# Sum-of-squares placement in spare PSUM columns, and finer-grained handover of the last tile, at the start of each feed-forward block

A Trainium2 kernel in raw Bass, reviewed for correctness before it was run.

## The reference

~~~python
import jax, jax.numpy as jnp
from jax import lax
import numpy as np
D_MODEL = 1024
BATCH = 1
SEQ = 1024
DEPTH = 2
DEC_BATCH = 8
DEC_SEQ = 1
PAST_LEN = 2048
PAGE_SIZE = 128
N_MIXERS = 2
N_ATTN_LAYERS = (DEPTH + 1) // 2
N_CONV_LAYERS = DEPTH // 2
N_HEADS = 16
HEAD_DIM = D_MODEL // N_HEADS
CONV_WIDTH = 3
D_FF = -(-8 * D_MODEL // (3 * 256)) * 256
Q_BLOCK = 128
RMS_EPS = 1e-6
FORGET_BIAS_INIT = 3.0
NEG_INF = -1e30
kernel_name = "fox_shortconv_hybrid_step"
def rmsnorm(x, g):
    xf = x.astype(jnp.float32)
    y = xf * lax.rsqrt(jnp.mean(xf * xf, axis=-1, keepdims=True) + RMS_EPS)
    return (y * g.astype(jnp.float32)).astype(x.dtype)
def swiglu(x, w_in, w_out):
    g, u = jnp.split(x @ w_in, 2, axis=-1)
    return (jax.nn.silu(g) * u) @ w_out
def fox_project(h, w_qkvf, b_f):
    B, T, _ = h.shape
    proj = h @ w_qkvf
    q, k, v, f = jnp.split(proj, [D_MODEL, 2 * D_MODEL, 3 * D_MODEL], axis=-1)
    q = q.reshape(B, T, N_HEADS, HEAD_DIM)
    k = k.reshape(B, T, N_HEADS, HEAD_DIM)
    v = v.reshape(B, T, N_HEADS, HEAD_DIM)
    logf = jax.nn.log_sigmoid((f + b_f).astype(jnp.float32))
    return q, k, v, logf
def fox_attend(q, cum_q, q_pos, k, v, cum_kT, k_pos):
    s = jnp.einsum('bqhd,bkhd->bhqk', q, k).astype(jnp.float32) * (HEAD_DIM ** -0.5)
    s = s + jnp.transpose(cum_q, (0, 2, 1))[..., None] - cum_kT[:, :, None, :]
    mask = k_pos[None, :] <= q_pos[:, None]
    s = jnp.where(mask[None, None], s, NEG_INF)
    p = jax.nn.softmax(s, axis=-1)
    return jnp.einsum('bhqk,bkhd->bqhd', p.astype(v.dtype), v)
def fox_prompt(q, k, v, logf):
    B, S, H, Dh = q.shape
    cum = jnp.cumsum(logf, axis=1)
    cum_kT = jnp.transpose(cum, (0, 2, 1))
    nb = S // Q_BLOCK
    qb = jnp.transpose(q.reshape(B, nb, Q_BLOCK, H, Dh), (1, 0, 2, 3, 4))
    cb = jnp.transpose(cum.reshape(B, nb, Q_BLOCK, H), (1, 0, 2, 3))
    starts = jnp.arange(nb, dtype=jnp.int32) * Q_BLOCK
    k_pos = jnp.arange(S, dtype=jnp.int32)
    def block(args):
        q_i, c_i, s0 = args
        q_pos = s0 + jnp.arange(Q_BLOCK, dtype=jnp.int32)
        return fox_attend(q_i, c_i, q_pos, k, v, cum_kT, k_pos)
    o = lax.map(block, (qb, cb, starts))
    return jnp.transpose(o, (1, 0, 2, 3, 4)).reshape(B, S, H * Dh)
def fox_sample(q, k, v, logf, ck, cv, clogf, page_table):
    DB, T, H, Dh = q.shape
    n_pages = page_table.shape[1]
    past = n_pages * PAGE_SIZE
    k_past = ck[page_table].reshape(DB, past, H, Dh)
    v_past = cv[page_table].reshape(DB, past, H, Dh)
    lf_past = clogf[page_table].reshape(DB, past, H).astype(jnp.float32)
    cum_past = jnp.cumsum(lf_past, axis=1)
    cum_new = cum_past[:, -1:] + jnp.cumsum(logf, axis=1)
    k_all = jnp.concatenate([k_past, k.astype(k_past.dtype)], axis=1)
    v_all = jnp.concatenate([v_past, v.astype(v_past.dtype)], axis=1)
    cum_kT = jnp.transpose(jnp.concatenate([cum_past, cum_new], axis=1), (0, 2, 1))
    q_pos = past + jnp.arange(T, dtype=jnp.int32)
    k_pos = jnp.arange(past + T, dtype=jnp.int32)
    o = fox_attend(q, cum_new, q_pos, k_all, v_all, cum_kT, k_pos)
    return o.reshape(DB, T, H * Dh)
def short_conv_mixer(h, prev, w_in, conv_k, w_out):
    T = h.shape[1]
    b, c, u = jnp.split(h @ w_in, 3, axis=-1)
    cu = c * u
    buf = jnp.concatenate([prev.astype(cu.dtype), cu], axis=1)
    y = conv_k[0] * buf[:, 0:T]
    for j in range(1, CONV_WIDTH):
        y = y + conv_k[j] * buf[:, j:j + T]
    return (b * y) @ w_out, buf[:, -(CONV_WIDTH - 1):]
def setup_inputs(seed: int = 0) -> dict:
    key = jax.random.key(seed)
    ks = jax.random.split(key, 24)
    n_pages = PAST_LEN // PAGE_SIZE
    n_used = DEC_BATCH * n_pages
    n_pool = n_used + (n_used + 3) // 4
    f32 = jnp.float32
    nrm = lambda k, shape, scale: jax.random.normal(k, shape, f32) * scale
    page_table = jax.random.permutation(ks[6], n_pool)[:n_used].reshape(DEC_BATCH, n_pages).astype(jnp.int32)
    return {
        "x_prompt": nrm(ks[0], (BATCH, SEQ, D_MODEL), 1.0),
        "x_sample": nrm(ks[1], (DEC_BATCH, DEC_SEQ, D_MODEL), 1.0),
        "cache_k": nrm(ks[2], (N_ATTN_LAYERS, n_pool, PAGE_SIZE, N_HEADS, HEAD_DIM), 1.0),
        "cache_v": nrm(ks[3], (N_ATTN_LAYERS, n_pool, PAGE_SIZE, N_HEADS, HEAD_DIM), 1.0),
        "cache_logf": jax.nn.log_sigmoid(FORGET_BIAS_INIT + nrm(ks[4], (N_ATTN_LAYERS, n_pool, PAGE_SIZE, N_HEADS), 1.0)),
        "state_conv": nrm(ks[5], (N_CONV_LAYERS, DEC_BATCH, CONV_WIDTH - 1, D_MODEL), 1.0),
        "page_table": page_table,
        "norm_mix": 1.0 + nrm(ks[7], (DEPTH, D_MODEL), 0.02),
        "norm_ffn": 1.0 + nrm(ks[8], (DEPTH, D_MODEL), 0.02),
        "w_ffn_in": nrm(ks[9], (DEPTH, D_MODEL, 2 * D_FF), D_MODEL ** -0.5),
        "w_ffn_out": nrm(ks[10], (DEPTH, D_FF, D_MODEL), D_FF ** -0.5),
        "norm_final": 1.0 + nrm(ks[11], (D_MODEL,), 0.02),
        "attn_w_qkvf": nrm(ks[12], (N_ATTN_LAYERS, D_MODEL, 3 * D_MODEL + N_HEADS), D_MODEL ** -0.5),
        "attn_b_f": FORGET_BIAS_INIT + nrm(ks[13], (N_ATTN_LAYERS, N_HEADS), 0.1),
        "attn_w_o": nrm(ks[14], (N_ATTN_LAYERS, D_MODEL, D_MODEL), D_MODEL ** -0.5),
        "conv_w_in": nrm(ks[15], (N_CONV_LAYERS, D_MODEL, 3 * D_MODEL), D_MODEL ** -0.5),
        "conv_kernel": nrm(ks[16], (N_CONV_LAYERS, CONV_WIDTH, D_MODEL), CONV_WIDTH ** -0.5),
        "conv_w_out": nrm(ks[17], (N_CONV_LAYERS, D_MODEL, D_MODEL), D_MODEL ** -0.5),
    }
def reference(x_prompt, x_sample, cache_k, cache_v, cache_logf, state_conv, page_table,
              norm_mix, norm_ffn, w_ffn_in, w_ffn_out, norm_final,
              attn_w_qkvf, attn_b_f, attn_w_o, conv_w_in, conv_kernel, conv_w_out):
    yp, ys = x_prompt, x_sample
    kp_l, vp_l, lp_l, ks_l, vs_l, ls_l, cp_l, cs_l = [], [], [], [], [], [], [], []
    for i in range(DEPTH):
        hp = rmsnorm(yp, norm_mix[i])
        hs = rmsnorm(ys, norm_mix[i])
        li = i // N_MIXERS
        if i % N_MIXERS == 0:
            qp, kp, vp, lfp = fox_project(hp, attn_w_qkvf[li], attn_b_f[li])
            qs, ks_, vs_, lfs = fox_project(hs, attn_w_qkvf[li], attn_b_f[li])
            mp = fox_prompt(qp, kp, vp, lfp) @ attn_w_o[li]
            ms = fox_sample(qs, ks_, vs_, lfs, cache_k[li], cache_v[li], cache_logf[li], page_table) @ attn_w_o[li]
            kp_l.append(kp); vp_l.append(vp); lp_l.append(lfp)
            ks_l.append(ks_); vs_l.append(vs_); ls_l.append(lfs)
        else:
            zeros_prev = jnp.zeros((yp.shape[0], CONV_WIDTH - 1, D_MODEL), yp.dtype)
            mp, cpn = short_conv_mixer(hp, zeros_prev, conv_w_in[li], conv_kernel[li], conv_w_out[li])
            ms, csn = short_conv_mixer(hs, state_conv[li], conv_w_in[li], conv_kernel[li], conv_w_out[li])
            cp_l.append(cpn); cs_l.append(csn)
        yp = yp + mp
        ys = ys + ms
        yp = yp + swiglu(rmsnorm(yp, norm_ffn[i]), w_ffn_in[i], w_ffn_out[i])
        ys = ys + swiglu(rmsnorm(ys, norm_ffn[i]), w_ffn_in[i], w_ffn_out[i])
    y_prompt = rmsnorm(yp, norm_final)
    y_sample = rmsnorm(ys, norm_final)
    return (y_prompt, y_sample,
            jnp.stack(kp_l), jnp.stack(vp_l), jnp.stack(lp_l),
            jnp.stack(ks_l), jnp.stack(vs_l), jnp.stack(ls_l),
            jnp.stack(cp_l), jnp.stack(cs_l))
_drawn_inputs = setup_inputs
def setup_inputs(seed=0):
    import zlib
    import numpy as np
    out = dict(_drawn_inputs(seed))
    spreads = {}
    factors = {}
    for name, (base, spread) in spreads.items():
        noise = np.random.default_rng([zlib.crc32(name.encode()), seed]).standard_normal(out[name].shape)
        drawn = base * np.exp(spread * noise) if base else spread * noise
        out[name] = __import__('jax').numpy.asarray(drawn.astype(out[name].dtype))
    for name, factor in factors.items():
        out[name] = (out[name] * factor).astype(out[name].dtype)
    return out
~~~

## The kernel before

This version passed the check below.

Parts that the change does not touch are left out, as marked.

~~~python
from contextlib import ExitStack, contextmanager
import concourse.bass as bass
from concourse import mybir
F32 = mybir.dt.float32
F32R = mybir.dt.float32r
BF16 = mybir.dt.bfloat16
I32 = mybir.dt.int32
ALU = mybir.AluOpType
ACT = mybir.ActivationFunctionType
X_AXIS = mybir.AxisListType.X
P = 128
NEG_INF = -1e30
RMS_EPS = 1e-6
class Count:
    def __init__(self, semaphore, step=1):
        self.sem, self.step, self.value, self.ups = semaphore, step, 0, 0
    def up(self):
        self.value = self.value + self.step
        self.ups += 1
        return self.value
@contextmanager
def counted_loop(engine, start, end, per):
# ... lines 23 to 37 left out
):
    _, S, D = x_prompt.shape
    NSEQ = x_sample.shape[0]
    _, POOL, PAGE, H, DH = cache_k.shape
    NPG = page_table.shape[1]
    DFF = w_ffn_out.shape[1]
    T = S + NSEQ
    KT = D // P
    TT = S // P
    NB = 3
    TB = T // NB
    BANK = 512
    NPAIR = H // 2
    QS = DH ** -0.5
    NPAGES = NSEQ * NPG
    KSLOT, VSLOT = 3, 3
    HID = DFF // P
    HN, HK = T // 2, KT // 2
    COMBO = [1, 0, 3, 2, 5, 6, 4]
    PAIRBANK = [0, 1, 2, 3, 0, 2, 3]
    FIRST_HI, FIRST, STEADY = [0, 1, 3, 2, 4, 5, 6], [0, 1, 2, 3, 4, 5, 6], [0, 1, 3, 4, 2, 5, 6]
    FIRST_SUMS, STEADY_SUMS = [1, 3, 2, 5], [1, 2, 3, 5]
    PASS = [range(0, 2), range(2, 8)]
    MSEQ = [0, 4, 1, 5, 2, 6, 3, 7]
    UNITS = [(7, 0), (7, 1), (6, 0), (6, 1), (5, 0), (5, 1), (4, 0), (4, 1), (3, 0), (2, 0), (1, 0), (0, 0)]
    BLOCKS = [(3, 0), (3, 1), (3, 2), (3, 3), (2, 0), (2, 1), (2, 2), (1, 0), (1, 1), (0, 0)]
    NSLOT, NUNIT, NBLK, TURN = 15, 12, 10, 5
    FILL = [[4, 6, 6, 5, 5, 2, 2, 2, 2, 2, 2, 2, 2, 3, 3]] * 6
    FILL += [[4, 6, 6, 5, 5, 2, 2, 2, 2, 2, 2, 2, 2, 1, 1], [4, 4, 4] + [0] * 12]
    TURN_V = [2] * 7 + [3]
    BASE, PACE = 8, 14
    KEYS = [2, 2, 3, 4, 4, 5, 6, 6, 7, 8, 8, 9, 10, 10, 11, 12]
    VALS = [4, 5, 5, 6, 7, 7, 8, 8, 9, 9, 10, 11, 11, 12, 12, 13]
    FRONT_KEYS = 6
    KEY_AT = [-1] * FRONT_KEYS + [0, 0, 1, 2, 2, 3, 4, 4, 5, 6]
    KEY_AT += [BASE + PACE * (b - 1) + g for b in range(1, NSEQ) for g in KEYS]
    NPROJ = 3 * KT
    VAL_AT = [-1] * (2 * KT) + [0, 1, 2, 3, 4, 5, 6, 7]
    VAL_AT += [BASE + PACE * b + g for b in range(NSEQ) for g in VALS]
    LAST_OF = {3: 3, 2: 6, 1: 8, 0: 9}
# ... lines 78 to 92 left out
    x_spill = nc.dram_tensor("x_spill", [KT, P, T], F32, kind="Internal").ap()
    o_spill = nc.dram_tensor("o_spill", [KT, P, S], F32, kind="Internal").ap()
    q_spill = nc.dram_tensor("q_spill", [NSEQ, D], F32, kind="Internal").ap()
# ... lines 96 to 98 left out
    with ctx:
        def sb(name, shape, dt, stack=ctx):
            return stack.enter_context(nc.sbuf_tensor(name, shape, dt))
        def sem(name):
            return ctx.enter_context(nc.semaphore(name))
        PS = ctx.enter_context(nc.psum_tensor("PS", [P, 8 * BANK], F32))
        def group(s):
            return PS[:, 3 * s * BANK:3 * (s + 1) * BANK].rearrange("p (b n) -> p b n", b=NB)[:, :, 0:TB]
        def bank(n, a=0, b=BANK):
            return PS[:, n * BANK + a:n * BANK + b]
        def ring(m):
            return [(NB * m + b) % 8 for b in range(NB)]
        def ring_parts(m):
            at, first = 0, ring(m)[0]
            while at < NB:
                n = min(NB - at, 8 - (first + at) % 8)
                yield at, (first + at) % 8, n
                at += n
        def blocks(ap):
            return ap.rearrange("p (b n) -> p b n", b=NB)
        RS_FIRST, RS_TAIL = 3 * BANK + 400, 5 * BANK + 400
        with ExitStack() as over:
            y_tok = sb("y_tok", [P, TT, D], F32, over)
            y_smp = sb("y_smp", [NSEQ, D], F32, over)
        with ExitStack() as alias:
            a_f32 = sb("a_f32", [P, 2 * KT * T - 2 * T], F32, alias)
            f01 = sb("f01", [P, 2 * T], F32, alias)
            sb("below_w", [P, 5 * KT * P], F32, alias)
            w5f = sb("w5f", [P, KT, P], F32, alias)
            rinv_w = sb("rinv_w", [P, T], F32R, alias)
        f0, f1 = f01[:, 0:T], f01[:, T:2 * T]
        a_all = sb("a_all", [P, 2 * KT * T], F32R)
        a_hi = a_all[:, 0:KT * T].rearrange("p (k t) -> p k t", t=T)
        a_lo = a_all[:, KT * T:2 * KT * T].rearrange("p (k t) -> p k t", t=T)
        c_hi = a_all[:, 0:7 * HK * HN].rearrange("p (k c n) -> p k c n", c=7, k=HK)
        raw = [sb(f"raw{s}", [P, KT, P], F32) for s in range(2)]
        w_hi = [sb(f"w_hi{s}", [P, KT, P], F32R) for s in range(2)]
        w_lo = [sb(f"w_lo{s}", [P, KT, P], F32R) for s in range(2)]
        rinv = sb("rinv", [P, T], F32)
        ident = sb("ident", [P, P], F32)
        ones = sb("ones", [P, P], F32)
        vecs = sb("vecs", [P, KT, 24], F32)
        o_smp = sb("o_smp", [P, KT, NSEQ], F32)
# ... lines 142 to 229 left out
        cf = c_f32[:, :, :, :].rearrange("p k c n -> p (k c n)")
        def tiles(flat, at, n):
            return flat[:, at:at + n * T].rearrange("p (k t) -> p k t", t=T)
        HEAVY = (3 * 7 + 3) * HN
# ... lines 234 to 248 left out
        wx_lo = wb[:, 4 * T + KT * P:4 * T + 2 * KT * P].rearrange("p (k n) -> p k n", n=P)
        def four(flat, at):
            return flat[:, at:at + HK * P].rearrange("p (k n) -> p k n", n=P)
        W_AT = [8 * T] + [4 * T + 2 * HK * P * c for c in range(4)]
# ... lines 253 to 259 left out
        ROWS = [TT, 7, 6, 5, 4, 0, 1, 2, 3]
        ROWBANK = [1, 0, 2, 3]
# ... lines 262 to 410 left out
        NORMS = dict(mix0=0, mix1=1, ffn0=2, ffn1=3, final=4)
        TAP = 5
        PREV = 8
        S_OUT, S_SUM, S_MAX, S_SPREAD = 0, 256, 272, 400
        HQ = H // 4
# ... lines 416 to 424 left out
        LAST = NPAIR - 1
        RAW1 = [KT, KT + HID + 1 + 3 * KT // 2 + KT]
        MM = [[w_count(3 * NPAIR - 1 - s) + KT + l * (4 * (HID - 1) + 3 * KT // 2 + KT) for s in range(2)] for l in range(2)]
        B_TILES = [KT + 1, KT + 1 + HID + 1 + KT]
# ... lines 429 to 629 left out
        def _(gp):
# ... lines 631 to 664 left out
            gp.memset(zt[:, :], 0.0)
            gp.memset(gone[:, :], 1.0).then_inc(sqa, KT)
            gp.wait_ge(cst, 7)
            gp.tensor_scalar(negd[:, :], sel_id[:, 0:NSEQ], -1.0, -NEG_INF, ALU.add, ALU.mult).then_inc(mfd, 1)
# ... lines 669 to 680 left out
            sums = Count(sqa)
            def add_squares(total, tile, first=False):
                gp.wait_ge(sqr, sq.up())
                if not first:
                    gp.wait_ge(sqa, sums.value)
                gp.tensor_tensor(total, total, tile, ALU.add).then_inc(sqa, 1)
                sums.up()
            def low_q(n):
# ... lines 689 to 712 left out
            def sample_scores(b):
# ... lines 714 to 716 left out
                bias = s_bias[:, :, b * NPG:(b + 1) * NPG].rearrange("p h g -> p g h")
                gp.tensor_tensor(z[:, 0:NPG, :], s_raw[:, :, :], bias, ALU.add).then_inc(zad, 1)
            def multiply_for(slot):
                for n in range(NPAGES):
# ... lines 721 to 772 left out
            def empty_sum(z3):
                gp.wait_ge(rs, rsc.up())
                then(gp.memset(z3, 0.0))
            def first_lows(l):
                jj = HID * l
                at = {c: n + 1 for n, c in enumerate(FIRST_HI)}
                A11, A12, A21, A22 = raw[0][:, 0:HK, :], raw[0][:, HK:KT, :], raw[1][:, 0:HK, :], raw[1][:, HK:KT, :]
                def low_(c, x=None):
                    gp.wait_ge(whs, 7 * jj + at[c])
                    hi, lo, sum_ = W(0, c)
                    gp.tensor_tensor(lo, sum_ if x is None else x, hi.bitcast(F32), ALU.subtract).then_inc(wls, 1)
                def sum_(c, a, b, op):
                    gp.tensor_tensor(W(0, c)[2], a, b, op).then_inc(wss, 1)
                low_(0, A11)
                gp.wait_ge(w_raw[1], 16 * (RAW1[l] + 1))
                gp.wait_ge(blo, B_TILES[l])
                sum_(1, A21, A22, ALU.add)
                add_squares(f0, f1)
                low_(1)
                for s in range(2):
                    gp.wait_ge(mm[s], MM[l][s])
                sum_(3, A11, A21, ALU.subtract)
                gp.wait_ge(wss, 4 * jj + 2)
                sum_(2, A22, W(0, 3)[2], ALU.subtract)
                gp.wait_ge(wss, 4 * jj + 3)
                add_squares(f0, f1)
                sum_(5, A12, W(0, 2)[2], ALU.subtract)
                gp.wait_ge(wss, 4 * jj + 4)
                low_(2)
                low_(3)
                low_(4, A12)
                low_(5)
                low_(6, A22)
            def w_lows(l, j):
                jj = HID * l + j
                at = {c: n + 1 for n, c in enumerate(STEADY)}
                sat = {c: n + 1 for n, c in enumerate(STEADY_SUMS)}
                A11, A12, A21, A22 = raw[0][:, 0:HK, :], raw[0][:, HK:KT, :], raw[1][:, 0:HK, :], raw[1][:, HK:KT, :]
                def low_(c, x=None):
                    gp.wait_ge(whs, 7 * jj + at[c])
                    hi, lo, sum_ = W(j, c)
                    gp.tensor_tensor(lo, sum_ if x is None else x, hi.bitcast(F32), ALU.subtract).then_inc(wls, 1)
                def sum_(c, a, b, op):
                    gp.wait_ge(mms, 7 * (jj - 1) + c + 1)
                    gp.tensor_tensor(W(j, c)[2], a, b, op).then_inc(wss, 1)
                low_(0, A11)
                gp.wait_ge(w_raw[1], 16 * (RAW1[l] + j + 1))
                sum_(1, A21, A22, ALU.add)
                gp.wait_ge(wss, 4 * jj + sat[1])
# ... lines 822 to 834 left out
            def inner_low(j):
                gp.wait_ge(bhi, hi_c.up())
                gp.tensor_tensor(fb_lo[:, j % 2, :], f1, fb_hi[:, j % 2, :].bitcast(F32), ALU.subtract).then_inc(blo, 1)
            def ffn_lows(l):
                first_lows(l)
# ... lines 840 to 874 left out
        def _(act):
# ... lines 876 to 897 left out
            then(act.activation(junk[:, :], xs4[:, :], ACT.Square, accum_out=rstd4[:, 0:1]))
            act.activation(rstd4[:, 1:2], rstd4[:, 0:1], ACT.Sqrt, bias=eps[:, :], scale=1.0 / D).then_inc(rsm, 1)
            sa, fe, rd = ctr(sqa, fev, rs)
            sa.value, rd.value = KT, 1
            def normed(m, x, norm, square_to):
                act.activation(a_hi[:, m, :] if isinstance(m, int) else
                               a_hi[:, bass.ds(m, 1), :].rearrange("p a t -> p (a t)"),
# ... lines 905 to 907 left out
                squares(x, square_to)
            def squares_free(late=0):
                act.wait_ge(sqa, sa.value - late)
            def squares(x, square_to):
                act.activation(square_to, x, ACT.Square).then_inc(sqr, 1)
                sa.up()
            def roots(tail=RS_TAIL):
                act.wait_ge(rs, rd.up())
                act.activation(rinv[:, S:T], PS[:, tail:tail + NSEQ], ACT.Sqrt, bias=eps[:, :],
                               scale=1.0 / D).then_inc(rq, 1)
                act.activation(rinv[:, 0:S], PS[:, 6 * BANK:8 * BANK], ACT.Sqrt, bias=eps[:, :],
                               scale=1.0 / D).then_inc(rq, 1)
            def high_q(n):
                s = w_slot(n)
# ... lines 922 to 946 left out
            act.wait_ge(sqr, TT)
            act.activation(rstd8[:, :], ssq[:, :], ACT.Sqrt, bias=eps[:, :], scale=1.0 / D).then_inc(ssd, 1)
            act.wait_ge(mm[0], 1)
            act.activation(gz[:, :], PS[0:H, 6 * BANK:8 * BANK], ACT.Copy).then_inc(gzc, 1)
            act.wait_ge(r8d, 1)
            for t in range(TT):
# ... lines 953 to 966 left out
            def exponentials(i, n):
                t, c = UNITS[n]
                a, w = unit_cols(n)
                for h in range(2):
# ... lines 971 to 973 left out
                    act.activation(probs(h, t)[:, a:a + w], bank(h, 0, w), ACT.Exp, bias=bias,
                                   accum_out=lsum[c][:, k:k + 1]).then_inc(exd, 1)
            def total(i, t):
                for h in range(2):
                    k = 2 * t + h
# ... lines 979 to 1204 left out
                    if c == 0:
                        act.wait_ge(w_raw[0], wr[0].value + 16 * max(1, 2 * j))
                    if c == 6:
                        act.wait_ge(w_raw[1], wr[1].value + 16 * (j + 1))
                    if c in sat:
                        act.wait_ge(wss, 4 * jj + sat[c])
                    if j > 0:
                        act.wait_ge(mms, 7 * (jj - 1) + c + 1)
                    x = {0: raw[0][:, 0:HK, :], 4: raw[0][:, HK:KT, :], 6: raw[1][:, HK:KT, :]}[c] if c in (0, 4, 6) \
                        else W(j, c)[2]
                    act.activation(W(j, c)[0], x, ACT.Copy).then_inc(whs, 1)
                    yield c
            def halves(i, norm):
                m, s = MSEQ[i], i % 2
                act.wait_ge(ev[s], evc[s].up())
                at = 1 if m < HK else 5
                act.activation(c_f32[:, m % HK, at:at + 2, :], x_res[:, m, :].rearrange("p (h n) -> p h n", h=2), ACT.Copy,
                               scale=vecs[:, m, NORMS[norm]:NORMS[norm] + 1]).then_inc(ahi, 1)
                squares_free()
                squares(x_res[:, m, :], f1)
            ctc = Count(ctd)
            def high_sums(i):
                m = MSEQ[i]
                act.wait_ge(ctd, ctc.up())
                c = slice(0, 2) if m < HK else slice(2, 7)
                act.activation(c_hi[:, m % HK, c, :], c_f32[:, m % HK, c, :], ACT.Copy).then_inc(chi, 1)
            def sums_pass(l, norm):
                w = w_highs(l, 0)
                for i in range(KT):
                    if i >= KT - 2:
                        next(w)
                    if i == 2 and l == 1:
                        act.wait_ge(outs, 32)
                    halves(i, norm)
                    if i + 2 < KT:
                        high(i % 2, 6)
                    if i == KT - 1:
                        next(w)
                        next(w)
                        next(w)
                    high_sums(i)
                roots(RS_FIRST)
                for _ in w:
                    pass
            pr = Count(prd)
            def inner_high(j):
                act.wait_ge(prd, pr.up())
                act.activation(fb_hi[:, j % 2, :], f1, ACT.Copy).then_inc(bhi, 1)
            def gate_silu(jj):
                act.wait_ge(iv, 8 * jj + 7)
                act.activation(f0, f0, ACT.Silu).then_inc(sil, 1)
            def ffn_highs(l, norm):
                for j in range(HID):
                    jj = HID * l + j
                    if j > 0:
                        act.wait_ge(w_raw[0], wr[0].value + 16 * (2 * (j - 1) + 3))
                        for s in range(2):
                            act.wait_ge(mm[s], done[s].value + 1 + 4 * (j - 1))
                        act.activation(w_hi[0][:, :, :], raw[0][:, :, :], ACT.Copy).then_inc(w_hid[0], 1)
                        inner_high(j - 1)
                    act.wait_ge(mms, 7 * jj + 1)
                    act.activation(two(f0[:, 0:HN]), pairbank(0), ACT.Copy).then_inc(iu, 1)
                    if j < HID - 1:
                        for c in w_highs(l, j + 1):
# ... lines 1269 to 1334 left out
        def _(pe):
            wlo = [Count(w_lod[s]) for s in range(2)]
            evd = [Count(ev[s]) for s in range(2)]
            def conv_product(s, parts=None):
                v, g = 1 - s, group(s)
                pe.wait_ge(w_lod[v], wlo[v].up())
                pe.wait_ge(ev[s], evd[s].up())
                for k in range(KT):
                    if parts:
                        pe.wait_ge(parts.sem, parts.up())
                    for n, (w, x) in enumerate(((w_hi[v], a_hi), (w_hi[v], a_lo), (w_lo[v], a_hi))):
                        for b in range(NB):
# ... lines 1347 to 1369 left out
            def gate_step(k):
                pe.wait_ge(alo, k + 1)
                for n, (w, x) in enumerate(((w_hi[0], a_hi), (w_hi[0], a_lo), (w_lo[0], a_hi))):
                    for b in range(2):
# ... lines 1374 to 1409 left out
            sq = Count(sqa)
            def sum_squares(total, tail):
                for _ in range(KT):
                    sq.up()
                pe.wait_ge(sqa, sq.value)
                pe.matmul(bank(6), ones[:, :], total[:, 0:BANK], start=True, stop=True)
                pe.matmul(bank(7), ones[:, :], total[:, BANK:S], start=True, stop=True)
                pe.matmul(PS[:, tail:tail + NSEQ], ones[:, :], total[:, S:T], start=True, stop=True)\
                  .then_inc(rs, 1)
            lo_parts = Count(alo)
            for _ in range(KT):
# ... lines 1421 to 1423 left out
            def sample_max(b):
# ... lines 1425 to 1427 left out
                else:
                    pe.wait_ge(q4d[2], 1)
                pe.transpose(PS[0:H, 7 * BANK + S_MAX:7 * BANK + S_MAX + P], zmax[:, :], ident[:, :]).then_inc(sa2, 1)
            def sample_spread(b):
                pe.wait_ge(sa3, b + 1)
# ... lines 1433 to 1463 left out
            def scores(i, n):
# ... lines 1465 to 1485 left out
                if diagonal:
                    for h in range(2):
                        pe.matmul(bank(h, t * P - a, t * P - a + P), ident_b[:, :], mask_b[:, :],
                                  start=False, stop=True).then_inc(sd, 1)
            def turn_block(i, x):
                jj, g = BLOCKS[x]
# ... lines 1492 to 1608 left out
            for n in range(2):
                ins = pe.matmul(bank(4 + n), ones[:, :], diag[:, 4 * n:4 * n + 4, :].rearrange("p t c -> p (t c)"),
                                start=True, stop=True)
            ins.then_inc(rs, 1)
            project(0, 1, 0, 3)
            proj_page(KT)
# ... lines 1615 to 1648 left out
            def out_pass(l, n, ready, fresh=False):
                for i in range(KT):
                    s, g = i % 2, group(i % 2)
                    pe.wait_ge(w_lod[s], wlo[s].up())
                    if i >= 2 or not fresh:
                        pe.wait_ge(ev[s], evd[s].up())
                    for q, m in enumerate(PASS[n]):
                        if i == 0:
                            pe.wait_ge(blo, ready[q])
                        hi, lo = bt(l, m)
                        for u, (w, x) in enumerate(((w_hi[s], hi), (w_hi[s], lo), (w_lo[s], hi))):
                            for b in range(NB):
                                ins = pe.matmul(g[:, b, :], w[:, q, :], x[:, b * TB:(b + 1) * TB],
                                                start=q == 0 and u == 0, stop=q == len(PASS[n]) - 1 and u == 2)
                    ins.then_inc(mm[s], 1)
            def next_norm(total, tail=RS_TAIL):
                pe.wait_ge(ev[1], evd[1].value + 1)
                sum_squares(total, tail)
            rqc = Count(rq)
            def first_normed():
                conv_product(0, parts=lo_parts)
                next_norm(s2)
                pe.wait_ge(rq, rqc.up())
                rqc.up()
            def turned_in(u):
                tok = slice(ROWS[u] * P, min(ROWS[u] * P + P, T))
                if u < 4:
                    pe.wait_ge(iv, 8 * (2 * HID - 1) + (2, 5, 6, 8)[u])
                else:
                    pe.wait_ge(row_dn, 2 * (u - 4) + 2)
                for m in range(KT):
                    out = row_bank(u, m // 4)[:, (m % 4) * P:(m % 4 + 1) * P]
                    pe.matmul(out, x_res[:, m, tok], ident[:, :], start=m % 4 == 0, stop=False, is_transpose=True,
                              skip_group_check=True)
            def row_steps(u, side, q, v, last=False):
                tok = slice(ROWS[u] * P, min(ROWS[u] * P + P, T))
                w_h, w_l = (w[:, 4 * side:4 * side + 4, :].rearrange("p m c -> p (m c)") for w in W_SLOT[v])
                for n, (h, w) in enumerate(((fb_hi, w_h), (fb_hi, w_l), (fb_lo, w_h))):
# ... lines 1687 to 1690 left out
            def final_product():
# ... lines 1692 to 1697 left out
                        row_steps(u, side, *K20)
                pe.wait_ge(w_lod[1], wlo[1].up())
                pe.wait_ge(blo, bl.up())
                for u in range(2):
                    for side in range(2):
                        row_steps(u, side, *K21, last=True)
                for u in range(2, TT + 1):
                    turned_in(u)
                    if u == 4:
                        pe.wait_ge(blo, bl.up())
                    for side in range(2):
                        row_steps(u, side, *K20)
                        row_steps(u, side, *K21, last=True)
            def half_steps(l, j, c, ks):
                x, out = COMBO[c], pairbank(PAIRBANK[c])
                W_hi, W_lo, _ = W(j, c)
                for k in ks:
                    if j == 0:
                        pe.wait_ge(alo, lo_parts.value + 2 * k + (1 if x < 2 else 2))
                    for n, (w, h) in enumerate(((W_hi, c_hi), (W_hi, c_lo), (W_lo, c_hi))):
                        for b in range(2):
                            ins = pe.matmul(out[:, b, :], w[:, k, :], h[:, k, x, b * (HN // 2):(b + 1) * (HN // 2)],
                                            start=k == 0 and n == 0, stop=k == HK - 1 and n == 2)
                if ks[-1] == HK - 1:
                    ins.then_inc(mms, 1)
            def first_pair(l):
                jj = HID * l
                pe.wait_ge(wls, 7 * jj + 1)
                if l == 1:
                    pe.wait_ge(iv, 8 * jj)
                pe.wait_ge(ev[0], evd[0].value + 1)
                half_steps(l, 0, 0, range(HK))
                pe.wait_ge(wls, 7 * jj + 2)
                pe.wait_ge(ev[1], evd[1].value + 1)
                half_steps(l, 0, 1, range(HK))
                next_norm(f0, RS_FIRST)
                pe.wait_ge(wls, 7 * jj + 3)
                half_steps(l, 0, 2, range(HK - 1))
                pe.wait_ge(wls, 7 * jj + 4)
                pe.wait_ge(rq, rqc.up())
                pe.wait_ge(rq, rqc.up())
                half_steps(l, 0, 3, range(HK - 1))
                half_steps(l, 0, 2, [HK - 1])
                half_steps(l, 0, 3, [HK - 1])
                for c in range(4, 7):
                    pe.wait_ge(wls, 7 * jj + c + 1)
                    freed(jj, c)
                    half_steps(l, 0, c, range(HK))
                lo_parts.value = lo_parts.value + KT
            def freed(jj, c):
                if c == 4:
                    pe.wait_ge(iu, jj + 1)
                if c == 5:
                    pe.wait_ge(iv, 8 * jj + 1)
                if c == 6:
                    pe.wait_ge(iv, 8 * jj + 4)
            def in_pair(l, j):
                jj = HID * l + j
                at = {c: n + 1 for n, c in enumerate(STEADY)}
                for c in range(7):
                    pe.wait_ge(wls, 7 * jj + at[c])
                    if c < 4:
                        pe.wait_ge(iv, 8 * jj - 8 + (5, 2, 6, 8)[c])
                    if c < 3:
                        tile = KT - 3 + c
                        pe.wait_ge(ev[tile % 2], evd[tile % 2].value + tile // 2 - HK + 2)
                    freed(jj, c)
                    half_steps(l, j, c, range(HK))
            W_SLOT = [(w_hi[0], w_lo[0]), (wx_hi, wx_lo)]
# ... lines 1767 to 1802 left out
            def last_first():
# ... lines 1804 to 1813 left out
                for m in range(2):
                    inner_steps(m, [(*K21, False, True)], range(NB - 1)).then_inc(mm[m], 1)
            def last_product(m):
                pe.wait_ge(ev[m % 2], evd[m % 2].up())
                inner_steps(m, [(*K20, True, False), (*K21, False, True)]).then_inc(mm[m % 2], 1)
            def ffn(l):
                first_pair(l)
# ... lines 1821 to 1854 left out
        def _(dve):
# ... lines 1856 to 1860 left out
            ah, rqc, rrc = ctr(ahi, rq, rr)
            def low_normed(m, x, norm):
                dve.wait_ge(ahi, ah.up())
                if isinstance(m, int):
# ... lines 1865 to 1869 left out
                dve.scalar_tensor_tensor(out=out, in0=x, scalar=g, in1=hi.bitcast(F32), op0=ALU.mult,
                                         op1=ALU.subtract).then_inc(alo, 1)
            def reciprocals():
                rqc.up()
                dve.wait_ge(rq, rqc.up())
                dve.reciprocal(rinv[:, :], rinv[:, :]).then_inc(rr, 1)
                dve.wait_ge(rr, rrc.up())
            def read_out(s, out, scale=1.0):
# ... lines 1878 to 1888 left out
            dve.tensor_copy(xsr[:, :, :].rearrange("p k b -> p (k b)"),
                            PS[:, 7 * BANK:7 * BANK + KT * NSEQ]).then_inc(xsd, 1)
            dve.wait_ge(rsm, 1)
            dve.reciprocal(rstd4[:, 0:1], rstd4[:, 1:2]).then_inc(rs4, 1)
            dve.wait_ge(vec_d, 1)
            dve.wait_ge(xsd, 1)
            dve.tensor_tensor(hs[:, :, :], xsr[:, :, :],
                              vecs[:, :, NORMS["mix0"]:NORMS["mix0"] + 1].to_broadcast([P, KT, NSEQ]), ALU.mult).then_inc(hsd, 1)
            g = NORMS["mix0"]
            lf3 = lf[:, :].rearrange("p (r h) -> p h r", h=H)
# ... lines 1899 to 1904 left out
            for m in range(KT + 1):
                if m < KT:
                    dve.wait_ge(ftr, m + 1)
                    if m >= 3:
                        dve.wait_ge(xsp[m % 3], 16 * (m // 3))
                        dve.wait_ge(alo, m - 2)
                    base = (2 + 2 * (m % 2)) * BANK
                    dve.tensor_copy(xf[m % 3][:, :], PS[:, base:base + S]).then_inc(fev, 1)
                if m > 0:
                    dve.wait_ge(fev, m)
                    dve.wait_ge(ahi, ah.up())
                    dve.scalar_tensor_tensor(out=a_lo[:, m - 1, 0:S], in0=xf[(m - 1) % 3][:, :], scalar=vecs[:, m - 1, g:g + 1],
                                             in1=a_hi[:, m - 1, 0:S].bitcast(F32), op0=ALU.mult, op1=ALU.subtract)\
                       .then_inc(alo, 1)
                if 5 <= m < KT:
                    gate_sums(2 * m - 10, 2 * m - 8)
# ... lines 1921 to 1939 left out
            dve.tensor_tensor(z3v, z3v, bf_bc[:, :].unsqueeze(1).to_broadcast([P, TT + 1, H]), ALU.add).then_inc(zzd, 1)
            dve.wait_ge(rs, 1)
            dve.tensor_copy(rinv[:, 0:S], PS[:, 4 * BANK:6 * BANK]).then_inc(rvd, 1)
            dve.wait_ge(fa, 1)
            dve.tensor_scalar(wt[:, :], et[:, :], 1.0, None, ALU.add).then_inc(wtd, 1)
# ... lines 1945 to 1993 left out
            def maxima(i, n):
# ... lines 1995 to 2001 left out
                if c == 1:
                    then(ins)
                    dve.tensor_reduce(nfin[:, 2 * t:2 * t + 2], nmax[:, t, :, :], X_AXIS, ALU.min).then_inc(mxd, 2)
            def sums(i, t):
                both = slice(2 * t, 2 * t + 2)
                if t >= 4:
                    dve.wait_ge(cma, 4 * i + 8 - t)
                else:
                    dve.wait_ge(exd, 2 * (NUNIT * i + 11 - t) + 2)
                dve.reciprocal(norm[1][:, both], (ltot if t >= 4 else lsum[0])[:, both]).then_inc(cmd, 1)
            def low_turned(i, x):
                for h in range(2):
# ... lines 2014 to 2047 left out
            dve.wait_ge(lgt, 1)
            dve.tensor_tensor_scan(cum[:, :], gone[:, :], PS[0:H, 6 * BANK:8 * BANK], 0.0, ALU.mult, ALU.add).then_inc(lgt, 1)
            dve.wait_ge(lgt, 2)
            dve.memset(bank(7), 1.0).then_inc(b7d, 1)
# ... lines 2052 to 2225 left out
            def add_out(m, s):
                dve.wait_ge(mm[s], done[s].up())
                dve.tensor_tensor(blocks(x_res[:, m, :]), group(s), blocks(x_res[:, m, :]), ALU.add).then_inc(ev[s], 1)
            def add_ring(m):
                s = m % 2
                dve.wait_ge(mm[s], done[s].up())
                x = blocks(x_res[:, m, :])
                for at, first, n in ring_parts(m):
                    src = PS[:, first * BANK:(first + n) * BANK].rearrange("p (b n) -> p b n", b=n)[:, :, 0:TB]
                    ins = dve.tensor_tensor(x[:, at:at + n, :], src, x[:, at:at + n, :], ALU.add)
                ins.then_inc(ev[s], 1)
            hic = Count(chi)
            ctc = Count(ctd)
            def half_sums(i, norm):
                m = MSEQ[i]
                k = m % HK
                dve.wait_ge(ahi, ah.up())
                def part(c):
                    return c_f32[:, k, c, :]
                if m < HK:
                    dve.tensor_tensor(part(0), part(2), part(1), ALU.subtract).then_inc(ctd, 1)
                else:
                    g = NORMS[norm]
                    then(dve.tensor_tensor(part(2), part(6), part(2), ALU.subtract))
                    then(dve.scalar_tensor_tensor(out=part(3), in0=x_res[:, k, 0:HN], scalar=vecs[:, k, g:g + 1],
                                                  in1=part(2), op0=ALU.mult, op1=ALU.add))
                    dve.tensor_tensor(part(4), part(5), part(3), ALU.subtract).then_inc(ctd, 1)
            def low_sums(i):
                m = MSEQ[i]
                c = slice(0, 2) if m < HK else slice(2, 7)
                dve.wait_ge(chi, hic.up())
                dve.tensor_tensor(c_lo[:, m % HK, c, :], c_f32[:, m % HK, c, :], c_hi[:, m % HK, c, :].bitcast(F32),
                                  ALU.subtract).then_inc(alo, 1)
            def sums_pass(norm):
                for i in range(KT):
                    add_out(MSEQ[i], i % 2)
                    if i > 0:
                        low_sums(i - 1)
                    half_sums(i, norm)
                low_sums(KT - 1)
                for s in range(2):
                    evc[s].value = done[s].value - done0[s]
            sl = Count(sil)
            prc = Count(prd)
            def inner(j):
                dve.wait_ge(iv, 8 * j + 8)
                then(dve.tensor_tensor(f1, f1, rinv[:, :], ALU.mult))
                dve.wait_ge(sil, sl.up())
                dve.tensor_tensor(f1, f1, f0, ALU.mult).then_inc(prd, 1)
                prc.up()
                bl.up()
            def inner_half(h, j):
                r = slice(h * HN, (h + 1) * HN)
                dve.tensor_tensor(f1[:, r], f1[:, r], f0[:, r], ALU.mult).then_inc(prd, 1)
                prc.up()
            def inner_half_low(h, q):
                r = slice(h * HN, (h + 1) * HN)
                dve.wait_ge(bhi, bh.value + HID + (1 if h == 0 else 0))
                dve.tensor_tensor(fb_lo[:, q, r], f1[:, r], fb_hi[:, q, r].bitcast(F32), ALU.subtract).then_inc(blo, 1)
                bl.up()
            def root_half(h):
                r = slice(h * HN, (h + 1) * HN)
                dve.reciprocal(rinv[:, r], rinv[:, r]).then_inc(rr, 1)
                rrc.up()
            def ffn(l, norm):
                g0, g1, u0, u1 = f0[:, 0:HN], f0[:, HN:T], f1[:, 0:HN], f1[:, HN:T]
                rqc.up()
                dve.wait_ge(rq, rqc.up())
                root_half(0)
                for j in range(HID):
# ... lines 2296 to 2316 left out
                    dve.wait_ge(iv, 8 * jj + 6)
                    dve.tensor_tensor(f0, f0, rinv[:, :], ALU.mult).then_inc(iv, 1)
                    if j == HID - 1:
                        then(dve.tensor_tensor(u1, u1, rinv[:, HN:T], ALU.mult))
# ... lines 2321 to 2349 left out
            for m in range(KT):
                s = m % 2
                dve.wait_ge(mm[s], done[s].up())
                dve.tensor_tensor(blocks(x_res[:, m, :]), group(s), blocks(x_old[:, m, :]), ALU.add).then_inc(ev[s], 1)
                if m == 1:
                    for n in range(2):
# ... lines 2356 to 2400 left out
_INS = ["x_prompt", "x_sample", "cache_k", "cache_v", "cache_logf", "state_conv", "page_table",
        "norm_mix", "norm_ffn", "w_ffn_in", "w_ffn_out", "norm_final",
        "attn_w_qkvf", "attn_b_f", "attn_w_o", "conv_w_in", "conv_kernel", "conv_w_out"]
def kernel(**inputs):
# ... lines 2405 to 2409 left out
    for name in _INS:
        a = _np.ascontiguousarray(inputs[name])
        arrays[f"in_{name}"] = a
        args.append(nc.dram_tensor(f"in_{name}", a.shape, mybir.dt.from_np(a.dtype), kind="ExternalInput").ap())
# ... lines 2414 to 2419 left out
    for i, shape in enumerate(outs):
        args.append(nc.dram_tensor(f"out_{i}", shape, F32, kind="ExternalOutput").ap())
# ... lines 2422 to 2425 left out
~~~

## The change

The change shortens the start of each feed-forward block, where seven-product matrix multiplication begins while the norm is still being computed. The sum of squares moves into columns 258 to 511 of banks 3 to 7, which the half-products leave unused, so it can run after the first four products without taking their banks. The last tile's high and low parts are released in three pieces (5:7, 2:4, 4:5) instead of one. The tensor engine can then start each product when its own piece is ready, and it waits on `rq` only before product 5.

~~~diff
--- before.py
+++ after.py
@@ -115,9 +115,11 @@
                 yield at, (first + at) % 8, n
                 at += n
         def blocks(ap):
             return ap.rearrange("p (b n) -> p b n", b=NB)
-        RS_FIRST, RS_TAIL = 3 * BANK + 400, 5 * BANK + 400
+        RS_TAIL = 5 * BANK + 400
+        SPARE, NSPARE = HN // 2, BANK - HN // 2
+        RS_AT, RS_FULL = 3, T // (BANK - HN // 2)
         with ExitStack() as over:
             y_tok = sb("y_tok", [P, TT, D], F32, over)
             y_smp = sb("y_smp", [NSEQ, D], F32, over)
         with ExitStack() as alias:
@@ -794,13 +796,13 @@
                 sum_(3, A11, A21, ALU.subtract)
                 gp.wait_ge(wss, 4 * jj + 2)
                 sum_(2, A22, W(0, 3)[2], ALU.subtract)
                 gp.wait_ge(wss, 4 * jj + 3)
-                add_squares(f0, f1)
                 sum_(5, A12, W(0, 2)[2], ALU.subtract)
                 gp.wait_ge(wss, 4 * jj + 4)
                 low_(2)
                 low_(3)
+                add_squares(f0, f1)
                 low_(4, A12)
                 low_(5)
                 low_(6, A22)
             def w_lows(l, j):
@@ -1219,16 +1221,28 @@
                 act.wait_ge(ev[s], evc[s].up())
                 at = 1 if m < HK else 5
                 act.activation(c_f32[:, m % HK, at:at + 2, :], x_res[:, m, :].rearrange("p (h n) -> p h n", h=2), ACT.Copy,
                                scale=vecs[:, m, NORMS[norm]:NORMS[norm] + 1]).then_inc(ahi, 1)
+                if i == KT - 1:
+                    act.activation(c_hi[:, m % HK, at:at + 2, :], x_res[:, m, :].rearrange("p (h n) -> p h n", h=2), ACT.Copy,
+                                   scale=vecs[:, m, NORMS[norm]:NORMS[norm] + 1]).then_inc(chi, 1)
                 squares_free()
                 squares(x_res[:, m, :], f1)
             ctc = Count(ctd)
             def high_sums(i):
                 m = MSEQ[i]
-                act.wait_ge(ctd, ctc.up())
-                c = slice(0, 2) if m < HK else slice(2, 7)
-                act.activation(c_hi[:, m % HK, c, :], c_f32[:, m % HK, c, :], ACT.Copy).then_inc(chi, 1)
+                parts = [slice(0, 2)] if m < HK else [slice(2, 7)] if i < KT - 1 else [slice(2, 4), slice(4, 5)]
+                for c in parts:
+                    act.wait_ge(ctd, ctc.up())
+                    act.activation(c_hi[:, m % HK, c, :], c_f32[:, m % HK, c, :], ACT.Copy).then_inc(chi, 1)
+            def first_roots():
+                act.wait_ge(rs, rd.up())
+                n = NSPARE * RS_FULL
+                spare = PS[:, RS_AT * BANK:(RS_AT + RS_FULL) * BANK].rearrange("p (b n) -> p b n", n=BANK)[:, :, SPARE:BANK]
+                act.activation(rinv[:, 0:n].rearrange("p (b n) -> p b n", n=NSPARE), spare, ACT.Sqrt, bias=eps[:, :],
+                               scale=1.0 / D).then_inc(rq, 1)
+                act.activation(rinv[:, n:T], bank(RS_AT + RS_FULL, SPARE, SPARE + T - n), ACT.Sqrt, bias=eps[:, :],
+                               scale=1.0 / D).then_inc(rq, 1)
             def sums_pass(l, norm):
                 w = w_highs(l, 0)
                 for i in range(KT):
                     if i >= KT - 2:
@@ -1242,9 +1256,9 @@
                         next(w)
                         next(w)
                         next(w)
                     high_sums(i)
-                roots(RS_FIRST)
+                first_roots()
                 for _ in w:
                     pass
             pr = Count(prd)
             def inner_high(j):
@@ -1663,8 +1677,17 @@
                     ins.then_inc(mm[s], 1)
             def next_norm(total, tail=RS_TAIL):
                 pe.wait_ge(ev[1], evd[1].value + 1)
                 sum_squares(total, tail)
+            def first_norm(total):
+                for _ in range(KT):
+                    sq.up()
+                pe.wait_ge(sqa, sq.value)
+                for b in range(RS_FULL + 1):
+                    n = min(NSPARE, T - NSPARE * b)
+                    ins = pe.matmul(bank(RS_AT + b, SPARE, SPARE + n), ones[:, :], total[:, NSPARE * b:NSPARE * b + n],
+                                    start=True, stop=True)
+                ins.then_inc(rs, 1)
             rqc = Count(rq)
             def first_normed():
                 conv_product(0, parts=lo_parts)
                 next_norm(s2)
@@ -1712,9 +1735,10 @@
                 x, out = COMBO[c], pairbank(PAIRBANK[c])
                 W_hi, W_lo, _ = W(j, c)
                 for k in ks:
                     if j == 0:
-                        pe.wait_ge(alo, lo_parts.value + 2 * k + (1 if x < 2 else 2))
+                        late = {2: 1, 3: 1, 4: 2}.get(x, 0) if k == HK - 1 else 0
+                        pe.wait_ge(alo, lo_parts.value + 2 * k + (1 if x < 2 else 2) + late)
                     for n, (w, h) in enumerate(((W_hi, c_hi), (W_hi, c_lo), (W_lo, c_hi))):
                         for b in range(2):
                             ins = pe.matmul(out[:, b, :], w[:, k, :], h[:, k, x, b * (HN // 2):(b + 1) * (HN // 2)],
                                             start=k == 0 and n == 0, stop=k == HK - 1 and n == 2)
@@ -1729,22 +1753,23 @@
                 half_steps(l, 0, 0, range(HK))
                 pe.wait_ge(wls, 7 * jj + 2)
                 pe.wait_ge(ev[1], evd[1].value + 1)
                 half_steps(l, 0, 1, range(HK))
-                next_norm(f0, RS_FIRST)
                 pe.wait_ge(wls, 7 * jj + 3)
                 half_steps(l, 0, 2, range(HK - 1))
                 pe.wait_ge(wls, 7 * jj + 4)
-                pe.wait_ge(rq, rqc.up())
-                pe.wait_ge(rq, rqc.up())
                 half_steps(l, 0, 3, range(HK - 1))
                 half_steps(l, 0, 2, [HK - 1])
                 half_steps(l, 0, 3, [HK - 1])
+                first_norm(f0)
                 for c in range(4, 7):
                     pe.wait_ge(wls, 7 * jj + c + 1)
                     freed(jj, c)
+                    if c == 5:
+                        pe.wait_ge(rq, rqc.up())
+                        pe.wait_ge(rq, rqc.up())
                     half_steps(l, 0, c, range(HK))
-                lo_parts.value = lo_parts.value + KT
+                lo_parts.value = lo_parts.value + KT + 2
             def freed(jj, c):
                 if c == 4:
                     pe.wait_ge(iu, jj + 1)
                 if c == 5:
@@ -2243,20 +2268,30 @@
                 def part(c):
                     return c_f32[:, k, c, :]
                 if m < HK:
                     dve.tensor_tensor(part(0), part(2), part(1), ALU.subtract).then_inc(ctd, 1)
+                    ctc.up()
                 else:
                     g = NORMS[norm]
                     then(dve.tensor_tensor(part(2), part(6), part(2), ALU.subtract))
-                    then(dve.scalar_tensor_tensor(out=part(3), in0=x_res[:, k, 0:HN], scalar=vecs[:, k, g:g + 1],
-                                                  in1=part(2), op0=ALU.mult, op1=ALU.add))
+                    sum3 = dve.scalar_tensor_tensor(out=part(3), in0=x_res[:, k, 0:HN], scalar=vecs[:, k, g:g + 1],
+                                                    in1=part(2), op0=ALU.mult, op1=ALU.add)
+                    if i < KT - 1:
+                        then(sum3)
+                    else:
+                        sum3.then_inc(ctd, 1)
+                        low_part(k, slice(5, 7))
+                        dve.wait_ge(ctd, ctc.up())
+                        low_part(k, slice(2, 4))
                     dve.tensor_tensor(part(4), part(5), part(3), ALU.subtract).then_inc(ctd, 1)
+                    ctc.up()
+            def low_part(k, c):
+                dve.wait_ge(chi, hic.up())
+                dve.tensor_tensor(c_lo[:, k, c, :], c_f32[:, k, c, :], c_hi[:, k, c, :].bitcast(F32),
+                                  ALU.subtract).then_inc(alo, 1)
             def low_sums(i):
                 m = MSEQ[i]
-                c = slice(0, 2) if m < HK else slice(2, 7)
-                dve.wait_ge(chi, hic.up())
-                dve.tensor_tensor(c_lo[:, m % HK, c, :], c_f32[:, m % HK, c, :], c_hi[:, m % HK, c, :].bitcast(F32),
-                                  ALU.subtract).then_inc(alo, 1)
+                low_part(m % HK, slice(0, 2) if m < HK else slice(2, 7) if i < KT - 1 else slice(4, 5))
             def sums_pass(norm):
                 for i in range(KT):
                     add_out(MSEQ[i], i % 2)
                     if i > 0:
~~~

## The check

The check is the build for the chip, then a run in the instruction-level simulator with its race detector on. The run must end, and the outputs must be finite and agree with the reference within bounds. The ways it can end:

A. it passes
B. a data race: two accesses to the same memory (SBUF, PSUM or DRAM) that nothing orders, a PSUM bank conflict among them
C. a semaphore race: a wait that different increments can meet, or an increment or clear that is not ordered with a wait and can change what the wait sees
D. deadlock or hang: instructions wait on each other for ever, whether the build finds the cycle, the simulator stops, or the run times out
E. NaN or inf turns up in an output or on the way
F. wrong values: finite, but they differ from the reference by more than the check allows
G. a read of memory that was never written or still holds another tile's data, or an access out of bounds
H. the build refuses the kernel: no space, an operand or instruction that the hardware rules do not allow, or a check of the builder such as low-precision accumulation
I. the chip stops the program with an error

## The review, before the run

Numbers: T=1032, HN=516, HK=4, KT=8, SPARE=258, NSPARE=254, RS_FULL=4.

**PSUM layout: safe.** `first_norm` writes four runs of 254 columns in banks 3–6 and 16 columns in bank 7. 4·254+16=1032, and `first_roots` reads the same map into `rinv`. Group 1 covers columns 0:344 of banks 3–5, but its last evacuation is awaited by `pe.wait_ge(ev[1], evd[1].value + 1)` before product 1. `start=True` clears a whole bank's written-bits, but products 1–3 are closed by then and their data stays. The old tail in bank 3 relied on the same property.

**PSUM conflicts: safe.** ACT reads pair 0 only after `first_roots`. DVE enters `ffn` only after both `rq` increments. Product 4 uses banks 0 and 1, and PE waits twice on `rq` before product 5 returns to banks 4 and 5. Product 3 now reaches banks 6 and 7 earlier, but its `alo` wait already follows all older ACT and DVE work.

**Counts: they agree.**
- `chi`: 7+1+2=10 increments per pass. DVE waits 7 times in `low_sums` for i<7 and 3 times for the last tile.
- `ctd`: 7+2=9 increments. ACT takes 9, and DVE's `ctc` follows with one `up` per increment.
- `alo`: 7+3=10. For k=3, x=5,6 waits for 8, x=2,3 for 9 and x=4 for 10. `lo_parts` advances by `KT + 2`.
- `rs` and `rq` keep one and two increments.

**Deadlock: none found.** The last `add_squares` needs `low_(2)` and `low_(3)`, hence `whs` 4, which ACT issues before `high_sums(7)`. `sum3` → ACT 2:4 → `low_part(2:4)` → `part(4)` → ACT 4:5 is acyclic.

**f0/f1: safe.** They are overwritten only after `rs` and `rq`.

**c_f32 against c_lo: the least trusted place.** The definition of `c_lo` is not shown, so its storage has to be inferred.
- `a_all` through `o_smp` takes 24200 words per partition: 16512+2048+4096+1032+256+192+64.
- `x_res` adds 8256 and `c_f32` (4·7·516) adds 14448, giving 46904.
- A separate `c_lo` of 14448 would give 61352 words. The Trainium skill's SBUF page gives 224 KiB per partition, which is 57344 words.
- All of these are live together, so `c_lo` must share its memory with one of them, most likely `c_f32`, with the residual taken in place.

The older code agrees. `part(3)` rebuilds the scaled first half from `x_res[:, k, 0:HN]` instead of reading `part(1)`, because `low_sums(i-1)` has already replaced parts 0 and 1.

Before the change, `part(4) = part(5) - part(3)` ran ahead of any low pass over 2:7. For i=7 the DVE order is now:
1. `sum3`, which writes part 3.
2. `low_part(k, slice(5, 7))`, which overwrites parts 5 and 6 with residuals.
3. `dve.wait_ge(ctd, ctc.up())`.
4. `low_part(k, slice(2, 4))`, which overwrites parts 2 and 3.
5. `dve.tensor_tensor(part(4), part(5), part(3), ALU.subtract)`.

Step 5 reads bytes that steps 2 and 4 wrote. Those steps signal only `alo`, and DVE never waits on `alo` here. The `ctd` wait covers `sum3`, and the `chi` waits cover ACT, so neither orders DVE after its own low passes. The Trainium skill's VectorE page says the drain does not make a same-engine read-after-write safe. The kernel protects every other such pair with `then(...)` or a wait on its own semaphore. The race detector should therefore stop on step 4 or 2 against step 5.

If that went unflagged, part 4 for k=3 would be a difference of two residuals. Product 6 would be grossly wrong in both layers. A wait alone would not cure this: `part(4)` must be computed before parts 3 and 5 are reduced.

**Numerics otherwise:** rounding `x_res * g` directly into `c_hi` is harmless, since the low part takes up any difference.

Chances: A 10, B 62, C 2, D 3, E 1, F 18, G 2, H 2, I 0.
Forecast: B.

## The result

The version failed with a data race.

~~~text
RaceCondition: Single-core race (core 0)
READ(c_f32) without proper synchronization with prior op WRITE(c_lo) which is DVE instruction #905, but this READ is only synchronized with DVE instructions through #904.
Prior Instruction I-31172 : DVE TensorTensor wait:S[chi]>=8 out=[dt.float32r@c_lo_set+13416:[[14448, 128], [1, 1032]]] in=[dt.float32@c_f32_set+13416:[[14448, 128], [1, 1032]], dt.float32@a_all_set+13416:[[16512, 128], [1, 1032]]] op=AluOpType.subtract  update:S[alo]++1
Current Instruction I-31176 : DVE TensorTensor out=[dt.float32@c_f32_set+12900:[[14448, 128], [1, 516]]] in=[dt.float32@c_f32_set+13416:[[14448, 128], [1, 516]], dt.float32@c_f32_set+12384:[[14448, 128], [1, 516]]] op=AluOpType.subtract  update:S[ctd]++1
~~~

## The repair

A later version passed the same check. Against the failing version:

~~~diff
--- before.py
+++ after.py
@@ -1730,19 +1730,19 @@
                         pe.wait_ge(blo, bl.up())
                     for side in range(2):
                         row_steps(u, side, *K20)
                         row_steps(u, side, *K21, last=True)
             def half_steps(l, j, c, ks):
                 x, out = COMBO[c], pairbank(PAIRBANK[c])
                 W_hi, W_lo, _ = W(j, c)
                 for k in ks:
                     if j == 0:
-                        late = {2: 1, 3: 1, 4: 2}.get(x, 0) if k == HK - 1 else 0
+                        late = {5: 1, 6: 1, 4: 2}.get(x, 0) if k == HK - 1 else 0
                         pe.wait_ge(alo, lo_parts.value + 2 * k + (1 if x < 2 else 2) + late)
                     for n, (w, h) in enumerate(((W_hi, c_hi), (W_hi, c_lo), (W_lo, c_hi))):
                         for b in range(2):
                             ins = pe.matmul(out[:, b, :], w[:, k, :], h[:, k, x, b * (HN // 2):(b + 1) * (HN // 2)],
                                             start=k == 0 and n == 0, stop=k == HK - 1 and n == 2)
                 if ks[-1] == HK - 1:
                     ins.then_inc(mms, 1)
             def first_pair(l):
                 jj = HID * l
@@ -2273,30 +2273,36 @@
                 else:
                     g = NORMS[norm]
                     then(dve.tensor_tensor(part(2), part(6), part(2), ALU.subtract))
                     sum3 = dve.scalar_tensor_tensor(out=part(3), in0=x_res[:, k, 0:HN], scalar=vecs[:, k, g:g + 1],
                                                     in1=part(2), op0=ALU.mult, op1=ALU.add)
                     if i < KT - 1:
                         then(sum3)
                     else:
                         sum3.then_inc(ctd, 1)
-                        low_part(k, slice(5, 7))
                         dve.wait_ge(ctd, ctc.up())
-                        low_part(k, slice(2, 4))
                     dve.tensor_tensor(part(4), part(5), part(3), ALU.subtract).then_inc(ctd, 1)
                     ctc.up()
             def low_part(k, c):
-                dve.wait_ge(chi, hic.up())
                 dve.tensor_tensor(c_lo[:, k, c, :], c_f32[:, k, c, :], c_hi[:, k, c, :].bitcast(F32),
                                   ALU.subtract).then_inc(alo, 1)
             def low_sums(i):
                 m = MSEQ[i]
-                low_part(m % HK, slice(0, 2) if m < HK else slice(2, 7) if i < KT - 1 else slice(4, 5))
+                dve.wait_ge(chi, hic.up())
+                if i < KT - 1:
+                    low_part(m % HK, slice(0, 2) if m < HK else slice(2, 7))
+                else:
+                    dve.wait_ge(ctd, ctc.value)
+                    dve.wait_ge(chi, hic.up())
+                    low_part(m % HK, slice(2, 4))
+                    low_part(m % HK, slice(5, 7))
+                    dve.wait_ge(chi, hic.up())
+                    low_part(m % HK, slice(4, 5))
             def sums_pass(norm):
                 for i in range(KT):
                     add_out(MSEQ[i], i % 2)
                     if i > 0:
                         low_sums(i - 1)
                     half_sums(i, norm)
                 low_sums(KT - 1)
                 for s in range(2):
                     evc[s].value = done[s].value - done0[s]
~~~

## Which parts matter

Each of these was run through the same check:

- the repair without its part at lines 1739 to 1739 (from `late = {2: 1, 3: 1, 4: 2}.get(x, 0) if k == HK - 1 else 0`) of the failing version: passed the check
- only the part of the repair at lines 2282 to 2284 (from `low_part(k, slice(5, 7))`) of the failing version: failed with a data race ("RaceCondition: Single-core race (core 0) / READ(c_f32) without proper synchronization with prior op WRITE(c_f32) which is DVE instruction #905, but this READ is only synchronized with DVE instructions through #904. / Prior Instruction I-31172 : DVE TensorTensor wait:S[ctd]>=8 out=[dt.float32@c_f32_set+12900:[[14448, 128], [1, 516]]] in=[dt.float32@c_f32_set+13416:[[14448, 128], [1, 516]], dt.float32@c_f32_set+12384:[[14448, 128], [1, 516]]] op=AluOpType.subtract  update:S[ctd]++1")
- only the part of the repair at lines 2288 to 2288 (from `dve.wait_ge(chi, hic.up())`) of the failing version: failed with a data race ("RaceCondition: Single-core race (core 0) / READ(c_f32) without proper synchronization with prior op WRITE(c_f32) which is DVE instruction #876, but this READ is only synchronized with DVE instructions through #875. / Prior Instruction I-31114 : DVE TensorTensor wait:S[ahi]>=9 out=[dt.float32@c_f32_set:[[14448, 128], [1, 516]]] in=[dt.float32@c_f32_set+1032:[[14448, 128], [1, 516]], dt.float32@c_f32_set+516:[[14448, 128], [1, 516]]] op=AluOpType.subtract  update:S[ctd]++1")
- only the part of the repair at lines 2293 to 2293 (from `low_part(m % HK, slice(0, 2) if m < HK else slice(2, 7) if i < KT - 1 `) of the failing version: deadlocked ("DeadlockException: Deadlock detected! / simulate(): machine quiescent with 14 timeline(s) still parked — deadlock: /   core 0 I-15480: parked on SemWait { wait: SyncWait { sync_type: semaphore, id: 112, ant_name: Some("w_lod0"), wait_mode: sem_ge_imm, wait_value: Some(20), wait_reg: None }, receive_overhead_ns: 12 }")
- the repair without its part at lines 2282 to 2284 (from `low_part(k, slice(5, 7))`) of the failing version: failed with a data race ("RaceCondition: Single-core race (core 0) / READ(a_all) without proper synchronization with prior op WRITE(a_all) which is Activation instruction #1066, but this READ is only synchronized with Activation instructions through #1065. / Prior Instruction I-8432 : ACT Activation out=[dt.float32r@a_all_set+13416:[[16512, 128], [1, 1032]]] in=[dt.float32@x_res_set+7224:[[8256, 128], [1, 1032]], 0, dt.float32@vecs_set+170:[[192, 128], [1, 1]], 0] func=ActivationFunctionType.Copy  update:S[chi]++1")
- the repair without its part at lines 2288 to 2288 (from `dve.wait_ge(chi, hic.up())`) of the failing version: deadlocked ("DeadlockException: Deadlock detected! / simulate(): machine quiescent with 14 timeline(s) still parked — deadlock: /   core 0 I-15480: parked on SemWait { wait: SyncWait { sync_type: semaphore, id: 112, ant_name: Some("w_lod0"), wait_mode: sem_ge_imm, wait_value: Some(20), wait_reg: None }, receive_overhead_ns: 12 }")

## Why

**The fault.** The change splits the last tile (i=7, m=7, k=3) so that parts 5:7, 2:4 and 4:5 are handed over separately. In `half_sums` the vector engine then runs, in code order:

1. `sum3`, which writes part 3 and increments `ctd`.
2. `low_part(k, slice(5, 7))`.
3. `dve.wait_ge(ctd, ctc.up())`.
4. `low_part(k, slice(2, 4))`.
5. `dve.tensor_tensor(part(4), part(5), part(3), ALU.subtract)`.

`c_lo` and `c_f32` share memory: the tool reports a write of one against a read of the other. Steps 2 and 4 replace with residuals the values that step 5 still needs.

**The message by numbers.** One k holds 7·516 = 3612 words, so k=3 starts at 10836.
- 13416 = 10836 + 5·516 is part 5. A write of 1032 words from there is step 2.
- The current instruction writes 12900 (part 4) and reads 13416 (part 5) and 12384 (part 3). That is step 5.
- `S[chi]>=8` is seven earlier tiles plus the first piece of the last one, so this is the first layer.

Step 2 increments only `alo`, on which DVE does not wait here. The wait in step 3 is for `ctd` 8, which covers DVE's work through `sum3` but neither low pass. Hence "only synchronized with DVE instructions through #904", with step 2 as #905.

**What removes it.** Three parts of the repair work together, and the repair without line 1739 passes with just these three.
- Lines 2282–2284: both low passes leave `half_sums`, so part 4 is formed from the unreduced parts 3 and 5. Alone, this fails with a race whose prior write is part 4 itself. The reader is not printed; it fits `low_part` on 4:5 in `low_sums(7)`, whose `chi` wait would then be only for 8.
- Line 2293: `low_sums(7)` now waits for `ctd` at `ctc.value` (9, after part 4) and for `chi` 8 and 9. It then reduces 2:4 and 5:7, and waits for `chi` 10 before 4:5.
- Line 2288: the `chi` wait moves from `low_part` to `low_sums`.

If the wait stays in both places, each low pass of the tiles before the last takes two steps of `hic`. In trip i=1 DVE runs `low_sums(0)` before `half_sums(1)`. ACT runs `high_sums(1)`, which waits for `ctd` 2 and then gives `chi` 2. DVE in `low_sums(0)` would wait for `chi` 2, and ACT for the `ctd` 2 that DVE issues later. Both runs with the doubled wait deadlock. The `w_lod0` waiter printed there is one of 14, and how it hangs on this cycle is not shown.

With the wait in neither place, the race is at part 0 of the first tile. That wait also ordered DVE after its own write, by way of `ctd`, ACT and `chi`. Keeping lines 2282–2284 as they were while taking the rest leaves 5:7 reading `c_hi` with nothing to order it after ACT's write, as the `a_all` message shows.

This is a cure and not a silencing: the order of computation changes. A wait on `alo` before step 5 would order the accesses but still subtract residuals (not run).

**What has nothing to do with it.** Line 1739 follows the new order of `alo`: 2:4 is the eighth, 5:7 the ninth, 4:5 the tenth. With the old map, parts 5 and 6 wait for only 8. PE has already waited for 9 at k=3 of product 2 (part 3), which comes earlier in its order, so the check passes. The new map lets the k=3 steps of products 2 and 3 start one increment sooner. The moved sum of squares and its spare columns are left as they were.

**Not settled.** The definition of `c_lo` is not printed, so equal base addresses are inferred. No run shows the output values of the failing order.

## On a chip

Yes: the program order itself reduces parts 3 and 5 before part 4 is formed, so a chip would most likely compute part 4 of k=3 from residuals and give finite wrong results without an error (not run). This rests on the code order and on the overlap the tool reports. The Trainium skill's VectorE page adds that the pipeline drain does not make a same-engine read-after-write safe, so part of what is read could also be stale.

## The review in hindsight

The review forecast B and named step 4 or 2 against step 5; the tool printed step 2 against step 5. The deciding step was to work out the storage of `c_lo`, whose definition is not printed. It added up the live words against the partition size, and it asked why `part(3)` is rebuilt from `x_res` and not read from `part(1)`. With an in-place residual established, the list of five DVE steps showed that the `ctd` wait covers `sum3` but neither low pass. It also said that a wait alone would not cure the fault, and the repair does reorder the computation.

One sentence goes too far: "The kernel protects every other such pair with `then(...)` or a wait on its own semaphore." `low_sums` reads part 0, which DVE wrote, and is ordered only through `ctd`, ACT and `chi`. The run that only drops the `chi` wait from `low_part` stops with that write of part 0 as the prior instruction; the reader is not printed, but `low_sums(0)` fits.

## What to carry to other kernels

When one pass is split into pieces that start earlier, list for each piece what it overwrites and which later instruction still reads the old values, counting views of the same memory under another name. Check that a same-engine pair is ordered by waits, or an explicit drain, that cover every earlier write to the bytes read; an increment on which the reading engine waits neither directly nor through another engine orders nothing for it. A wait on another engine can also carry the order of an engine after its own write, so before moving or dropping such a wait, find everything it ordered and recount its counter.
